# A change to a kernel

A Trainium2 kernel in Tile. Each change is traced through the code before it is run; then its result is given, and at the end why.

## The inputs

From the reference program:

~~~python
D_MODEL = 1024
BATCH = 1
SEQ = 512
DEPTH = 2
GRID_W = 64
CTX_LEN = 256
N_BRANCH = 4
MIX_W = D_MODEL // N_BRANCH
HEAD_DIM = 64
N_HEADS = MIX_W // HEAD_DIM
MLSTM_CHUNK = 128
DECAY_LORA = 32
ICLR_LORA = 32
GATE_LORA = 64
RWKV_GN_EPS = 64e-5
Q_LORA = 192
KV_LORA = 128
QK_NOPE = 64
QK_ROPE = 32
V_HEAD = HEAD_DIM
ROPE_BASE = 10000.0
Q_BLOCK = 128
LRU_C = 8.0
CONV_W = 4
LRU_BLOCKS = N_HEADS
LRU_BS = MIX_W // LRU_BLOCKS
D_FF = 4 * D_MODEL
ALPHA = (2 * DEPTH) ** 0.25
BETA = (8 * DEPTH) ** -0.25
LN_EPS = 1e-5
RMS_EPS = 1e-6
MLSTM_COLS = 4 * MIX_W + 4 * N_HEADS
RWKV_COLS = 3 * MIX_W + 2 * DECAY_LORA + 2 * ICLR_LORA + GATE_LORA
MLA_COLS = Q_LORA + KV_LORA + QK_ROPE
LRU_COLS = MIX_W
IN_WIDTHS = (N_BRANCH * D_MODEL, MLSTM_COLS, RWKV_COLS, MLA_COLS, LRU_COLS)
D_IN = N_BRANCH * D_MODEL + MLSTM_COLS + RWKV_COLS + MLA_COLS + LRU_COLS
kernel_name = 'hybrid_flow_trunk_mlstm_rwkv7_mla_rglru'
~~~

The reference program's inputs, by name, type and shape:

~~~text
x: float32 [1, 512, 1024]
c: float32 [1, 1024]
ctx: float32 [1, 256, 1024]
c_ctx: float32 [1024]
w_mod: float32 [2, 1024, 6144]
b_mod: float32 [2, 6144]
w_in: float32 [2, 1024, 6704]
mlstm_gate_b: float32 [2, 2, 2, 4]
mlstm_norm_g: float32 [2, 256]
rwkv_mu: float32 [2, 960]
rwkv_w0: float32 [2, 2, 256]
rwkv_w2: float32 [2, 2, 32, 256]
rwkv_a0: float32 [2, 2, 256]
rwkv_a2: float32 [2, 2, 32, 256]
rwkv_g2: float32 [2, 64, 256]
rwkv_kk: float32 [2, 256]
rwkv_ka: float32 [2, 256]
rwkv_rk: float32 [2, 4, 64]
rwkv_gn_g: float32 [2, 256]
mla_qn_g: float32 [2, 192]
mla_kvn_g: float32 [2, 128]
mla_wuq: float32 [2, 192, 384]
mla_wuk: float32 [2, 128, 256]
mla_wuv: float32 [2, 128, 256]
lru_conv_w: float32 [2, 4, 256]
lru_conv_b: float32 [2, 256]
lru_wa: float32 [2, 2, 4, 64, 64]
lru_ba: float32 [2, 2, 256]
lru_wx: float32 [2, 2, 4, 64, 64]
lru_bx: float32 [2, 2, 256]
lru_lambda: float32 [2, 2, 256]
w_branch: float32 [2, 4, 256, 1024]
w_out: float32 [2, 1024, 1024]
ln1_g: float32 [2, 1024]
ln1_b: float32 [2, 1024]
w_ff1: float32 [2, 1024, 4096]
w_ff2: float32 [2, 4096, 1024]
ln2_g: float32 [2, 1024]
ln2_b: float32 [2, 1024]
~~~

## The kernel

This version passes the check below. Parts that the changes do not touch are left out, as marked.

~~~python
from contextlib import ExitStack
import numpy as np
import concourse.bass as bass
import concourse.bacc as bacc
import concourse.tile as tile
from concourse import mybir
from concourse.bass_utils import run_bass_kernel_spmd
F32 = mybir.dt.float32
F32R = mybir.dt.float32r
BF16 = mybir.dt.bfloat16
AF = mybir.ActivationFunctionType
ALU = mybir.AluOpType
AX = mybir.AxisListType
PSUM = bass.MemoryType.PSUM
DRAM = bass.MemoryType.DRAM
D = 1024
NCTX = 256
NLAT = 512
T = NCTX + NLAT
DEPTH = 2
MIX = 256
ALPHA = (2 * DEPTH) ** 0.25
EXPMH = float(np.exp(-0.5))
VEC = {}
# ... lines 25 to 29 left out
]:
    VEC[_name] = (_n, _w)
    _n += _w
NVEC = _n
SMC = {}
# ... lines 35 to 38 left out
NSM = _n
CST = {}
_n = 0
for _name, _w in [
    ("ident", 128), ("bones", 128), ("ones", 128), ("msc", 256), ("lev", 160), ("id32", 32),
    ("rope", 769), ("rst64", 64 * 2 + 1), ("selmod", 2),
]:
    CST[_name] = (_n, _w)
    _n += _w
NCST = _n
IP = dict(r0=32, k0=33, v0=34, r1=35, k1=36, v1=37, wdad=38, cqgd=39, lru0=40, lru1=41, cq0=42, ckv=43, mix2=44,
          mq0=45, mk0=46, mv0=47, mo0=48, mq1=49, mk1=50, mv1=51, mo1=52)
NIP = 53
# ... lines 52 to 78 left out
def _swap(idx):
    return idx[8:16] + idx[0:8] + idx[24:32] + idx[16:24]
def _constants():
# ... lines 82 to 90 left out
    m1 = np.where(isrho, s >= t, s > t)
# ... lines 92 to 94 left out
    for l in range(5):
        b = 1 << l
        m = ((tt // b) ^ (ss // b)) == 1
        lev.append(np.where(m, -1.0 if l == 0 else 1.0, 0.0))
    put("lev", np.concatenate(lev, 1).astype(np.float32))
    put("id32", (tt == ss).astype(np.float32))
    rope = np.zeros((128, 769), np.float32)
    rope[0:64] = (np.arange(769) % 128 != 0).astype(np.float32)[None]
    q = 8
    inv = (1.0 / (np.float32(10000.0) ** (np.arange(q, dtype=np.float32) / np.float32(q)))).astype(np.float32)
    row = np.repeat(np.arange(NLAT // 64, dtype=np.float32), 64)
    col = np.tile(np.arange(64, dtype=np.float32), NLAT // 64)
    ar = (row[:, None] * inv).astype(np.float32)
    ac = (col[:, None] * inv).astype(np.float32)
    rope[64:96, 0:NLAT] = np.concatenate([np.cos(ar), np.cos(ar), np.cos(ac), np.cos(ac)], 1).T
    rope[96:128, 0:NLAT] = np.concatenate([-np.sin(ar), np.sin(ar), -np.sin(ac), np.sin(ac)], 1).T
    put("rope", rope)
    put("rst64", np.broadcast_to((np.arange(129) % 64 != 0).astype(np.float32)[None], (128, 129)))
    sel = np.zeros((4, 2), np.float32)
    sel[0, 0] = sel[2, 0] = 1.0
    sel[1, 1] = sel[3, 1] = 1.0
    put("selmod", sel)
    return c
def _kblocks(w):
    k, n = w.shape
    return w.reshape(k // 128, 128, n // 128, 128).transpose(2, 1, 0, 3)
def _layout(inp):
# ... lines 122 to 125 left out
    a["cc"] = np.stack([g["c"][0], g["c_ctx"]], 1).reshape(8, 128, 2).transpose(1, 0, 2)
    a["wmod"] = g["w_mod"].reshape(DEPTH, 2, 4, 128, 24, 256).transpose(0, 4, 1, 3, 2, 5)
    cols = _inproj_columns()
    win = np.zeros((DEPTH, NIP, 128, 8, 128), np.float32)
    for i in range(NIP):
        ix = np.array(cols[i])
# ... lines 132 to 140 left out
    def pv(name, arr):
        n = arr.shape[1] // 128
        vec[:, :, VEC[name][0]:VEC[name][0] + n] = arr.reshape(DEPTH, n, 128).transpose(0, 2, 1)
# ... lines 144 to 198 left out
    a["mml"] = np.concatenate([np.where(i[:, None] <= i[None, :], 0.0, -1e30),
                               np.where(i[:, None] >= i[None, :], 0.0, -1e30)], 1).astype(np.float32)
    return {k: np.ascontiguousarray(v) for k, v in a.items()}
GC = 2
A, B = slice(0, 64), slice(64, 128)
CTX, LAT = (0, NCTX), (NCTX, T)
NF, NK = 15, 19
RATE = (0.3, 2.0)
class Trunk:
    def __init__(self, tc, ins, out, dbg=None, depth=DEPTH, stop=None):
        self.tc, self.nc, self.ins, self.out = tc, tc.nc, ins, out
        self.dbg = dbg or {}
        self.depth = depth
        self.stop = stop
    def dump(self, name, ap):
        if name in self.dbg:
            self.nc.sync.dma_start(self.dbg[name], ap)
    def c(self, name, rows=slice(0, 128), a=0, b=None):
        o, w = CST[name]
        return self.cst[rows, o + a:o + (w if b is None else b)]
    def v(self, name, i=0, rows=slice(0, 128)):
        o = VEC[name][0] + i
        return self.vec[rows, o:o + 1]
    def dv(self, name, i=0, rows=slice(0, 128)):
        o = self.dvo[name] + i
        return self.dvec[rows, o:o + 1]
    def bias(self, val):
        i = self.bidx[val]
        return self.cbias[:, i:i + 1]
    def f(self, nm, shape=(128, T), dt=F32):
        return self.sp.tile(list(shape), dt, tag="f", name=nm, bufs=NF)
    def k(self, nm, shape=(128, T), dt=F32):
        return self.sp.tile(list(shape), dt, tag="k", name=nm, bufs=NK)
    def sbt(self, nm, shape, tag=None, bufs=1, dt=F32):
        return self.sp.tile(list(shape), dt, tag=tag or nm, name=nm, bufs=bufs)
    def fp(self, nm):
        return self.pp.tile([128, 512], F32, tag="fp", name=nm, bufs=2)
    def kp(self, nm):
        return self.pp.tile([128, 512], F32, tag="kp", name=nm, bufs=2)
    def split(self, hi, lo, src):
        self.nc.scalar.activation(hi, src, AF.Copy)
        self.nc.vector.tensor_tensor(lo, src, hi.bitcast(F32), op=ALU.subtract)
    def run(self):
        nc, tc = self.nc, self.tc
        with ExitStack() as ctx:
            pool = lambda name, **k: ctx.enter_context(tc.tile_pool(name=name, bufs=1, **k))
            self.cp = pool("const")
            self.wp = pool("weights")
            self.hp = pool("acts")
            self.sp = pool("slots")
            self.dram = pool("dram", space=DRAM)
            self.l = 0
            self.modulation()
            self.mods = [self.cp.tile([128, 48, 2], F32, name=f"mod{l}") for l in range(self.depth)]
            self.vecs = [self.cp.tile([128, NVEC], F32, name=f"vec{l}") for l in range(self.depth)]
            self.cst = self.cp.tile([128, NCST], F32, name="cst")
            self.cbias = self.cp.tile([128, 6], F32, name="cbias")
            self.bidx = {}
            for i, val in enumerate((1e-12, 1.0, 1e-5, 1e-6, 64e-5, 1e-5 / (ALPHA * ALPHA))):
                nc.vector.memset(self.cbias[:, i:i + 1], val)
                self.bidx[val] = i
            self.xd = self.dram.tile([128, 8, T], F32, name="xd")
            self.od = self.dram.tile([4, 128, 2, T], F32, name="od")
            self.rkv = self.dram.tile([128, 3, T], F32, name="rkv")
            self.su = self.dram.tile([2, 36, T], F32, name="su")
            for l in range(self.depth):
                self.layer(l)
                if self.stop is not None and self.stop[0] == l:
                    return
    def load_w(self, src, key=None):
        nc = self.nc
        if key is not None and key in self.wcache:
            return self.wcache[key]
        raw = self.wp.tile([128, 1024], F32, tag="wraw", bufs=2, name="wraw")
        nc.sync.dma_start(raw, src)
        hi = self.wp.tile([128, 1024], F32R, tag="whi", bufs=2, name="whi")
        lo = self.wp.tile([128, 1024], F32R, tag="wlo", bufs=2, name="wlo")
        self.split(hi, lo, raw)
        w = (hi.rearrange("p (k m) -> p k m", m=128), lo.rearrange("p (k m) -> p k m", m=128))
        self.wcache = dict(list(self.wcache.items())[-1:])
        self.wcache[key if key is not None else object()] = w
        return w
    wcache = {}
    def ps_full(self):
        return self.pp.tile([128, 1024], F32, tag="m2", name="m2", bufs=2 if self.full else 1), 256
    def ps_one(self, a0, wide=False):
        tags = (["m2"] if self.full else ["m1", "m1"]) + (["fp"] if wide else [])
        tags += ["m2"] if wide and not self.full else []
        tag = tags[self.rr % len(tags)]
        self.rr += 1
        n = {"m2": 2 if self.full else 1, "m1": 2, "fp": 2}[tag]
        t = self.pp.tile([128, 1024 if tag == "m2" else 512], F32, tag=tag, name=tag, bufs=n)
        return t[:, 0:512], -a0
    rr = 0
    def ps_for(self, rngs, wide=False):
        return self.ps_full() if len(rngs) == 2 else self.ps_one(rngs[0][0], wide)
    def ranges(self, full):
        return [CTX, LAT] if full else [LAT]
    pe = 0.0
    def mm(self, out, lhsT, rhs, start, stop):
        n = int(np.prod(out.shape[1:]))
        w = max(0.107, n * 0.00042) if rhs.dtype in (F32R, BF16) else max(0.107, n * 0.00168)
        self.pe += w * (1.0 if lhsT.shape[0] > 64 else 0.7)
        self.nc.tensor.matmul(out, lhsT=lhsT, rhs=rhs, start=start, stop=stop)
    def mm32(self, out, lhsT, rhs, row, col):
        self.pe += 0.035
        self.nc.tensor.matmul(out, lhsT=lhsT, rhs=rhs, start=True, stop=True, tile_position=(32 * row, 32 * col))
    def tr(self, out, src, ident):
        self.pe += 0.22
        self.nc.tensor.transpose(out, src, ident)
    def tick(self, latency=1.0):
        return latency
    def mm3(self, ps, off, w, ks, act, aks, rngs):
        nc = self.nc
        (whi, wlo), (ahi, alo) = w, act
        n = len(ks)
        for i, (k, ak) in enumerate(zip(ks, aks)):
            for j, (ww, aa) in enumerate(((whi, ahi), (whi, alo), (wlo, ahi))):
                for a, b in rngs:
                    self.mm(ps[:, a + off:b + off], lhsT=ww[:, k, :], rhs=aa[ak][:, a:b],
                                     start=(i == 0 and j == 0), stop=(i == n - 1 and j == 2))
    def mmf(self, ps, lhsT, rhs_fn, rngs, off, start=True, stop=True):
        for a, b in rngs:
            self.mm(ps[:, a + off:b + off], lhsT=lhsT, rhs=rhs_fn(a, b), start=start, stop=stop)
    def inproj(self, name, full):
        i = IP[name] if isinstance(name, str) else name
        w = self.load_w(self.ins["win"][self.l, i])
        ps, off = self.ps_for(self.ranges(full))
        self.mm3(ps, off, w, range(8), self.h, range(8), self.ranges(full))
        return ps, off
    def modulation(self):
        nc = self.nc
        ccs = self.cp.tile([128, 8, 2], F32, name="ccs")
        nc.sync.dma_start(ccs, self.ins["cc"])
        th = self.cp.tile([128, 8, 2], F32, name="ccth")
        nc.scalar.activation(th, ccs, AF.Tanh, scale=0.5)
        nc.vector.tensor_scalar(th, th, 0.5, 0.5, op0=ALU.mult, op1=ALU.add)
        nc.vector.tensor_tensor(ccs, th, ccs, op=ALU.mult)
        sr = self.cp.tile([128, 8, 128], F32R, name="ccsr")
        z = self.cp.tile([128, 128], F32, name="zeros")
        nc.gpsimd.memset(z, 0.0)
        nc.vector.tensor_copy(sr, z.unsqueeze(1).to_broadcast([128, 8, 128]))
        nc.vector.tensor_copy(sr[:, :, 0:2], ccs)
        nc.vector.tensor_tensor(sr[:, :, 2:4], ccs, sr[:, :, 0:2].bitcast(F32), op=ALU.subtract)
        self.sr = sr
    def mod_block(self, l, blk):
        nc = self.nc
        ps = self.fp("pmod")
        for half in range(2):
            hi, lo = self.load_w(self.ins["wmod"][l, blk, half])
            hi, lo = (z.rearrange("p (k a) m -> p k (a m)", a=2) for z in (hi, lo))
            for k in range(4):
                for j, w in enumerate((hi, lo)):
                    self.mm(ps[:, 0:256], lhsT=self.sr[:, 4 * half + k, :], rhs=w[:, k, :],
                                     start=(half == 0 and k == 0 and j == 0), stop=(half == 1 and k == 3 and j == 1))
        row = self.cp.tile([128, 256], F32, tag="modrow", name="modrow", bufs=2)
        nc.scalar.activation(row, ps[:, 0:256], AF.Copy)
        pq = self.fp("pq")
        for half in range(2):
            self.mm(pq[:, 2 * half:2 * half + 2], lhsT=row[:, 128 * half:128 * half + 128],
                    rhs=self.c("selmod"), start=True, stop=True)
        j = 2 * blk
        o = VEC["b_mod"][0] + j
        nc.vector.tensor_tensor(self.mods[l][:, j:j + 2, :], pq[:, 0:4].rearrange("p (a b) -> p a b", b=2),
                                self.vecs[l][:, o:o + 2].unsqueeze(2).to_broadcast([128, 2, 2]), op=ALU.add)
    def layer(self, l):
        nc, tc = self.nc, self.tc
        self.l = l
        full = self.full = l < DEPTH - 1
        with ExitStack() as ctx:
            self.pp = ctx.enter_context(tc.tile_pool(name=f"psum{l}", bufs=1, space=PSUM, reuse_waits="tile"))
            self.vec = self.vecs[l]
            self.mod = self.mods[l]
            if l == 0:
                nc.sync.dma_start(self.vecs[0], self.ins["vec"][0])
                nc.sync.dma_start(self.cst, self.ins["cst"])
                for blk in range(8):
                    self.mod_block(0, blk)
                for j in range(1, self.depth):
                    nc.sync.dma_start(self.vecs[j], self.ins["vec"][j])
            self.derived()
            if l == 0:
                self.first_h()
            self.todo = [(m, b) for m in range(l, self.depth) for b in range(24) if (m, b) not in self.moddone]
            self.moddone |= set(self.todo)
            self.mixers()
            if self.stop == (l, "mix"):
                return
            self.merge_last()
            self.post(l)
    moddone = {(0, b) for b in range(8)}
    def more_mod(self, n):
        for _ in range(min(n, len(self.todo))):
            self.mod_block(*self.todo.pop(0))
    def derived(self):
        nc = self.nc
        self.dvo = {}
        n = 0
        for nm, w in [("hmu", 8), ("omu", 8), ("w0h", 4), ("a0h", 4), ("kaA", 2), ("kaB", 2), ("bah", 4), ("bxh", 4),
                      ("sl", 4), ("slh", 4), ("mngh", 2), ("tmp", 12), ("hs1", 16), ("hb1", 16), ("hs2", 16), ("hb2", 16),
                      ("gm1", 16), ("gm2", 16)]:
            self.dvo[nm] = n
            n += w
        self.dvec = self.cp.tile([128, n], F32, tag="dvec", name="dvec", bufs=2)
        V = lambda nm: self.vec[:, VEC[nm][0]:VEC[nm][0] + VEC[nm][1]]
        Dv = lambda nm, w: self.dvec[:, self.dvo[nm]:self.dvo[nm] + w]
        self.Dv2 = lambda nm: Dv(nm, 16).rearrange("p (a b) -> p a b", b=2)
        ts = lambda o, i, a, b: nc.vector.tensor_scalar(o, i, a, b, op0=ALU.mult, op1=ALU.add)
        ts(Dv("hmu", 8), V("mu"), 0.5, 0.0)
        ts(Dv("omu", 8), V("mu"), -1.0, 1.0)
        ts(Dv("w0h", 4), V("w0"), 0.5, 0.0)
        ts(Dv("a0h", 4), V("a0"), 0.5, 0.0)
        ts(Dv("kaA", 2), V("ka"), -0.5, 1.0)
        ts(Dv("kaB", 2), V("ka"), 0.5, 0.0)
        ts(Dv("bah", 4), V("ba"), 0.5, 0.0)
        ts(Dv("bxh", 4), V("bx"), 0.5, 0.0)
        ts(Dv("mngh", 2), V("mng"), 0.5, 0.0)
        t = Dv("tmp", 12)
        nc.vector.scalar_tensor_tensor(t[:, 0:4], V("lam"), -1.0, V("lam"), op0=ALU.mult, op1=ALU.min)
        nc.scalar.activation(t[:, 4:8], t[:, 0:4], AF.Exp)
        nc.scalar.activation(t[:, 8:12], t[:, 4:8], AF.Ln, bias=self.bias(1.0))
        nc.vector.tensor_scalar(t[:, 0:4], V("lam"), -1.0, 0.0, op0=ALU.mult, op1=ALU.max)
        nc.vector.tensor_tensor(t[:, 0:4], t[:, 0:4], t[:, 8:12], op=ALU.add)
        ts(Dv("sl", 4), t[:, 0:4], 8.0, 0.0)
        ts(Dv("slh", 4), t[:, 0:4], 4.0, 0.0)
    def norm_scales(self, which):
        nc = self.nc
        if which == 1:
            m, sh, sc, gt = self.mod, 24, 32, 16
        else:
            m, sh, sc, gt = (self.mods[self.l + 1] if self.l + 1 < self.depth else None), 0, 8, 40
        gm = self.Dv2(f"gm{which}")
        nc.vector.tensor_scalar(gm, self.mod[:, gt:gt + 8, :], 1.0 / ALPHA, 0.0, op0=ALU.mult, op1=ALU.add)
        if m is None:
            return
        V = lambda nm: self.vec[:, VEC[nm][0]:VEC[nm][0] + 8].unsqueeze(2).to_broadcast([128, 8, 2])
        g, b = self.Dv2(f"hs{which}"), self.Dv2(f"hb{which}")
        nc.vector.tensor_scalar(g, m[:, sc:sc + 8, :], 1.0, 1.0, op0=ALU.mult, op1=ALU.add)
        nc.vector.tensor_tensor(b, g, V(f"ln{which}_b"), op=ALU.mult)
        nc.vector.tensor_tensor(b, b, m[:, sh:sh + 8, :], op=ALU.add)
        nc.vector.tensor_tensor(g, g, V(f"ln{which}_g"), op=ALU.mult)
    def new_h(self):
        t = lambda nm: [self.hp.tile([128, T], F32R, tag="h", name=nm, bufs=16) for _ in range(8)]
        self.h = (t("hhi"), t("hlo"))
    def first_h(self):
        nc = self.nc
        sc = self.Dv2("hs2")
        nc.vector.tensor_scalar(sc, self.mod[:, 8:16, :], 1.0, 1.0, op0=ALU.mult, op1=ALU.add)
        self.new_h()
        for k in range(8):
            xt = self.f("xt")
            nc.sync.dma_start(xt, self.ins["xT"][:, k, :])
            h32 = self.f("h32")
            for (a, b), j in ((LAT, 0), (CTX, 1)):
                nc.vector.tensor_scalar(h32[:, a:b], xt[:, a:b], sc[:, k, j:j + 1], self.mod[:, k, j:j + 1],
                                        op0=ALU.mult, op1=ALU.add)
            self.split(self.h[0][k], self.h[1][k], h32)
    def mixers(self):
        nc = self.nc
        self.cqgd = self.k("cqgd")
        if self.l == 0:
            self.mml = self.cp.tile([128, 2, 128], F32, name="mml")
            nc.sync.dma_start(self.mml, self.ins["mml"].rearrange("p (d k) -> p d k", d=2))
        self.smr = self.k("smr")
        nc.sync.dma_start(self.smr, self.ins["sm"][self.l, :, 0:768])
        threads = [[self.rwkv(), 0.0, RATE[0]], [self.foreground(), 0.0, RATE[1]]]
        filler = self.filler()
        now = 0.0
        self.pe = 0.0
        while threads or filler:
            ready = [t for t in threads if t[1] <= now]
            if ready:
                t = ready[0]
                try:
                    latency = next(t[0])
                    now += self.pe
                    t[1] = now + latency * t[2]
                except StopIteration:
                    threads.remove(t)
            elif filler:
                try:
                    next(filler)
                    now += self.pe
                except StopIteration:
                    filler = None
            else:
                now = min(t[1] for t in threads)
            self.pe = 0.0
    def foreground(self):
        yield from self.lru()
        yield from self.mla()
        yield from self.mlstm()
        self.z = [None] * 8
        for n in (3, 2, 0):
            yield from self.gates(n, n == 3)
    def filler(self):
        yield from self.second_pair()
        while self.todo:
            self.more_mod(1)
            yield
    def store_o(self, n, t, o):
        self.nc.sync.dma_start(self.od[n, :, t, :] if self.full else self.od[n, :, t, 256:768],
                               o if self.full else o[:, 256:768])
        self.dump(f"o{n}{t}_{self.l}", o)
    def gates(self, n, first):
        nc = self.nc
        full = self.full
        q0 = 0 if full else 256
        R = self.ranges(full)
        ohi, olo = [None] * 2, [None] * 2
        for t in range(2):
            ot = self.f("ot")
            nc.sync.dma_start(ot[:, q0:T], self.od[n, :, t, q0:T])
            ohi[t], olo[t] = self.f("ohi", dt=F32R), self.f("olo", dt=F32R)
            self.split(ohi[t][:, q0:T], olo[t][:, q0:T], ot[:, q0:T])
        for dt in range(8):
            raw = self.wp.tile([128, 256], F32, tag="wbraw", bufs=2, name="wbraw")
            nc.sync.dma_start(raw, self.ins["wbr"][self.l, n, dt])
            hi = self.wp.tile([128, 256], F32R, tag="wbhi", bufs=2, name="wbhi")
            lo = self.wp.tile([128, 256], F32R, tag="wblo", bufs=2, name="wblo")
            self.split(hi, lo, raw)
            wb = tuple(z.rearrange("p (k m) -> p k m", m=128) for z in (hi, lo))
            ps, off = self.inproj(8 * n + dt, full)
            th = self.f("gth")
            nc.scalar.activation(th[:, q0:T], ps[:, q0 + off:T + off], AF.Tanh, scale=0.5)
            ps, off = self.ps_for(R)
            self.mm3(ps, off, wb, range(2), (ohi, olo), range(2), R)
            if first:
                self.z[dt] = self.f("z")
            dst = self.z[dt] if first else th
            nc.vector.scalar_tensor_tensor(dst[:, q0:T], th[:, q0:T], 1.0, ps[:, q0 + off:T + off], op0=ALU.add, op1=ALU.mult)
            if not first:
                nc.gpsimd.tensor_tensor(self.z[dt][:, q0:T], self.z[dt][:, q0:T], th[:, q0:T], op=ALU.add)
            yield self.tick()
    def merge_last(self):
        nc = self.nc
        q0 = 0 if self.full else 256
        self.zs = ([], [])
        for dt, _ in enumerate(self.gates(1, False)):
            al = self.k if dt < 5 else self.f
            hi, lo = al("zhi", dt=F32R), al("zlo", dt=F32R)
            z = self.z[dt]
            nc.scalar.activation(hi[:, q0:T], z[:, q0:T], AF.Copy, scale=0.5)
            nc.vector.scalar_tensor_tensor(lo[:, q0:T], z[:, q0:T], 0.5, hi[:, q0:T].bitcast(F32),
                                           op0=ALU.mult, op1=ALU.subtract)
            self.zs[0].append(hi)
            self.zs[1].append(lo)
        self.z = None
    def post(self, l):
        nc = self.nc
        full = self.full
        q0 = 0 if full else 256
        allr = self.ranges(full)
        groups = [(LAT, 0), (CTX, 1)] if full else [((256, 512), 0), ((512, 768), 0)]
        nredo = 3 if full else 5
        while self.todo:
            self.more_mod(1)
        self.norm_scales(1)
        self.norm_scales(2)
        x = []
        for et in range(8):
            x.append(self.f("x"))
            nc.sync.dma_start(x[et][:, q0:T], self.ins["xT"][:, et, q0:T] if l == 0 else self.xd[:, et, q0:T])
        def proj(srcs, act, which, last):
            gm = self.Dv2(f"gm{which}")
            if last:
                self.new_h_next = None
            gens = []
            for gi, (rng, col) in enumerate(groups if last else [(None, None)]):
                ets = list(range(8))
                if gi == 1:
# ... lines 570 to 590 left out
        for _ in gens[0]:
            pass
        def ff1(q, i, fa, rr):
            w = self.load_w(self.ins["wf1"][l, 8 * q + i], ("1", q, i))
            ps, off = self.ps_for(rr, True)
            self.mm3(ps, off, w, range(8), self.h, range(8), rr)
            a, b = rr[0][0], rr[-1][1]
            rl = self.k("rl")
            nc.scalar.activation(rl[:, a:b], ps[:, a + off:b + off], AF.Relu)
            nc.gpsimd.tensor_tensor(rl[:, a:b], rl[:, a:b], rl[:, a:b], op=ALU.mult)
            self.split(fa[0][i][:, a:b], fa[1][i][:, a:b], rl[:, a:b])
# ... lines 602 to 622 left out
    def stats(self, rng):
        return [self.k("s1"), self.k("s2"), rng]
    def add_stat(self, s, x, n):
        a, b = s[2]
        e = n % 2
        eng = (self.nc.gpsimd, self.nc.vector)[e]
        if n < 2:
            s.append(x)
        elif n < 4:
            eng.tensor_tensor(s[e][:, a:b], s[3 + e][:, a:b], x[:, a:b], op=ALU.add)
        else:
            eng.tensor_tensor(s[e][:, a:b], s[e][:, a:b], x[:, a:b], op=ALU.add)
    def layer_norm(self, x, s, rng, col, which):
# ... lines 636 to 639 left out
        R = slice(a, b)
        nxt = which == 1 or l + 1 < self.depth
        ps = self.fp("pmu")[:, 0:n]
# ... lines 643 to 654 left out
        ps = self.fp("pvar")[:, 0:n]
# ... lines 656 to 680 left out
    def lru(self):
        nc = self.nc
        f3 = self.f
        W = [(0, 256), (256, 768)]
        for t in range(2):
            ps, off = self.inproj(f"lru{t}", True)
            up = f3("lrup", (128, 773))
            nc.gpsimd.memset(up[:, 0:2], 0.0)
            nc.gpsimd.memset(up[:, 258:260], 0.0)
            nc.gpsimd.memset(up[:, 772:773], 0.0)
            lw = f3("lruw")
            nc.sync.dma_start(lw[:, 0:512], self.ins["lruw"][self.l, :, 512 * t:512 * t + 512])
            nc.scalar.activation(up[:, 2:258], ps[:, 256:512], AF.Copy)
            nc.scalar.activation(up[:, 260:772], ps[:, 512:1024], AF.Copy)
            yield self.tick()
            xc = f3("xc")
            for (a, b), o in (((0, 256), 0), ((256, 768), 2)):
                nc.vector.tensor_scalar(xc[:, a:b], up[:, a + o:b + o], self.v("conv_w", t), self.v("conv_b", t),
                                        op0=ALU.mult, op1=ALU.add)
                for j in range(1, 4):
                    nc.vector.scalar_tensor_tensor(xc[:, a:b], up[:, a + o + j:b + o + j], self.v("conv_w", 2 * j + t),
                                                   xc[:, a:b], op0=ALU.mult, op1=ALU.add)
            hs = []
            for d in range(2):
                g = []
                for gi in range(2):
                    c0 = (d * 2 + gi) * 128
                    ps, off = self.ps_full()
                    self.mmf(ps, lw[:, c0:c0 + 128], lambda a, b: xc[:, a:b], W, off)
                    th = f3("lth")
                    nc.scalar.activation(th, ps[:, 256:1024], AF.Tanh, bias=self.dv(("bah", "bxh")[gi], 2 * d + t), scale=0.5)
                    g.append(th)
                s = f3("ls")
                nc.vector.tensor_scalar(s, g[0], self.dv("slh", 2 * d + t), self.dv("slh", 2 * d + t), op0=ALU.mult, op1=ALU.add)
                tq = f3("ltq")
                nc.scalar.activation(tq, s, AF.Tanh)
                a_ = f3("la")
                nc.scalar.activation(a_, s, AF.Exp, scale=-1.0)
                nc.vector.tensor_scalar(tq, tq, 1e-18, None, op0=ALU.max)
                l1 = f3("ll1")
                nc.scalar.activation(l1, tq, AF.Ln, scale=2.0)
                nc.scalar.activation(tq, tq, AF.Ln, bias=self.bias(1.0))
                nc.vector.tensor_tensor(l1, l1, tq, op=ALU.subtract)
                nc.scalar.activation(l1, l1, AF.Exp, scale=0.5)
                nc.vector.scalar_tensor_tensor(tq, g[1], 1.0, xc, op0=ALU.add, op1=ALU.mult)
                nc.vector.scalar_tensor_tensor(tq, tq, 0.5, l1, op0=ALU.mult, op1=ALU.mult)
                hh = f3("lh")
                if d == 0:
                    nc.vector.tensor_tensor_scan(hh, a_, tq, 0.0, op0=ALU.mult, op1=ALU.add)
                else:
                    nc.vector.tensor_tensor_scan(hh[:, 0:256][:, ::-1], a_[:, 0:256][:, ::-1], tq[:, 0:256][:, ::-1],
                                                 0.0, op0=ALU.mult, op1=ALU.add)
                    nc.vector.tensor_tensor_scan(hh[:, 256:768][:, ::-1], a_[:, 256:768][:, ::-1],
                                                 tq[:, 256:768][:, ::-1], hh[:, 0:1], op0=ALU.mult, op1=ALU.add)
                hs.append(hh)
                yield self.tick()
            nc.vector.tensor_tensor(hs[0], hs[0], hs[1], op=ALU.add)
            self.store_o(3, t, hs[0])
            yield self.tick()
    def mla(self):
        nc = self.nc
        full = self.full
        f3 = self.f
        R = self.ranges(full)
        q0 = 0 if full else 256
        W = self.ranges(True)
        w1, w2 = f3("mlaw1"), f3("mlaw2")
        nc.sync.dma_start(w1, self.ins["sm"][self.l, :, 768:1536])
        nc.sync.dma_start(w2, self.ins["sm"][self.l, :, 1536:2304])
        def rms(parts, n, g, rngs, lo):
            sq = f3("sq")
            ps, off = self.ps_for(rngs)
# ... lines 753 to 763 left out
        A = slice(0, 128)
        L = slice(0, 64)
        ps, off = self.inproj("ckv", True)
# ... lines 767 to 770 left out
        ps, off = self.inproj("cq0", full)
# ... lines 772 to 775 left out
        ps, off = self.inproj("mix2", True)
# ... lines 777 to 845 left out
    def rope(self, ps, off, dst, rngs):
        nc = self.nc
        P, S = slice(64, 96), slice(96, 128)
        if len(rngs) == 2:
            nc.scalar.activation(dst[P, 0:256], ps[P, off:off + 256], AF.Copy)
        lat = slice(256 + off, 768 + off)
        tmp = self.f("frope")[:, 0:NLAT]
        nc.vector.tensor_tensor(dst[P, 256:768], ps[P, lat], self.c("rope", P, 0, NLAT), op=ALU.mult)
        nc.vector.tensor_tensor(tmp[P], ps[S, lat], self.c("rope", S, 0, NLAT), op=ALU.mult)
        nc.vector.tensor_tensor(dst[P, 256:768], dst[P, 256:768], tmp[P], op=ALU.add)
    def mlstm(self):
        nc = self.nc
        full = self.full
        f3 = self.f
        G = slice(0, 36)
        W = self.ranges(True)
# ... lines 862 to 897 left out
        m1 = c6(m[R1], 0)
# ... lines 899 to 925 left out
    def mlstm_pair(self, pair, tk):
        nc = self.nc
        full = self.full
        f3 = self.f
        W = self.ranges(True)
        q0 = 0 if full else 256
        c0 = q0 // 128
        fp = self.fp
        ps, off = self.inproj(f"mk{pair}", True)
# ... lines 935 to 937 left out
        ps, off = self.inproj(f"mv{pair}", True)
# ... lines 939 to 944 left out
        for src, dst in ((k, kt), (v, vt)):
# ... lines 946 to 954 left out
        ps, off = self.inproj(f"mq{pair}", full)
# ... lines 956 to 958 left out
        ps, off = self.inproj(f"mo{pair}", full)
# ... lines 960 to 1064 left out
        yield self.tick()
    def shifted(self, name, idx, dst, full=True, tmp=None):
        nc = self.nc
        tmp = tmp or self.k
        ps, off = self.inproj(name, full)
        pad = tmp("kpad", (128, 772))
        lo = 0 if full else 256
# ... lines 1072 to 1083 left out
        nc.vector.tensor_tensor(dst[:, 256:768], dst[:, 256:768], tmp[:, 257:769], op=ALU.add)
    def rwkv(self):
        nc = self.nc
        full = self.full
        lo = 0 if full else 256
        wd = self.k("kwdad")
        for p in range(2):
            r, k, v = self.k("kr"), self.k("kk"), self.k("kv")
            if p == 0:
                self.shifted("r0", 0, r, full)
                yield 8.0
                self.shifted("cqgd", 7, self.cqgd, full)
                nc.scalar.activation(self.cqgd[B, lo:T], self.cqgd[B, lo:T], AF.Tanh, scale=0.5)
                nc.vector.tensor_scalar(self.cqgd[B, lo:T], self.cqgd[B, lo:T], 0.5, 0.5, op0=ALU.mult, op1=ALU.add)
                yield 8.0
                self.shifted("wdad", 6, wd)
                for d in range(2):
                    x = slice(64 * d, 64 * d + 32)
                    nc.scalar.activation(wd[x], wd[x], AF.Tanh)
                yield 8.0
                self.shifted("k0", 1, k)
                yield 8.0
                self.shifted("v0", 2, v)
                yield 8.0
            else:
                for i, (t, a) in enumerate(((r, lo), (k, 0), (v, 0))):
                    nc.sync.dma_start(t[:, a:T], self.rkv[:, i, a:T])
                yield 5.0
            yield from self.rwkv_pair(p, wd, r, k, v)
    def second_pair(self):
        nc = self.nc
        for i, nm in enumerate(("r1", "k1", "v1")):
            f = self.full or i > 0
            lo = 0 if f else 256
            t = self.f("rkv")
            self.shifted(nm, 3 + i, t, f, self.f)
            nc.sync.dma_start(self.rkv[:, i, lo:T], t[:, lo:T])
            yield self.tick()
    def rwkv_pair(self, p, wd, r, k, v):
        nc = self.nc
        full = self.full
        W = self.ranges(True)
        R = self.ranges(full)
        q0 = 0 if full else 256
        t3 = self.k
        kp = self.kp
        def bones(x, a, b, lhsT=None):
            ps = kp("kpw")[:, 0:b - a]
            self.mm(ps, lhsT=self.c("bones") if lhsT is None else lhsT, rhs=x[:, a:b], start=True, stop=True)
            return ps
# ... lines 1134 to 1148 left out
        S = self.sbt("kS", [128, 2, 64], bufs=2)
# ... lines 1150 to 1153 left out
        for i in range(ng):
# ... lines 1155 to 1158 left out
            for st in range(GC):
                S = self.rwkv_step(un, plan[i], (st, GC - 1 - st), y, S, full or i >= ngc, written,
# ... lines 1161 to 1183 left out
    def rwkv_prep(self, p, pos, wd, r, k, v, kk, un, prev, last):
        nc = self.nc
        N2 = 2 * GC
        NT = 64 * GC
# ... lines 1188 to 1191 left out
        def both(ap):
            return ap.rearrange("p (w t) -> p w t", t=NT)[:, w0:stop:step, :].rearrange("p d (c k) -> p d c k", k=64)
        kp = self.kp
        gs = [self.k("kg") for _ in range(4)]
        tA, tB, tC = (self.k("kt") for _ in range(3))
        wide = lambda t: t[:, 0:128 * N2].rearrange("p (n k) -> p n k", k=128)
# ... lines 1198 to 1200 left out
        KR, SA, SB, BT = (wide(t) for t in gs)
# ... lines 1202 to 1204 left out
        BK = wide(tC)
# ... lines 1206 to 1215 left out
        nc.vector.tensor_tensor_scan(dk(c)[:, 0], self.c("rst64", a=0, b=NT), dk(lw)[:, 0], 0.0, op0=ALU.mult, op1=ALU.add)
        nc.vector.tensor_tensor_scan(dk(c)[:, 1][:, ::-1], self.c("rst64", a=1, b=NT + 1)[:, ::-1], dk(lw)[:, 1][:, ::-1], 0.0,
                                     op0=ALU.mult, op1=ALU.add)
# ... lines 1219 to 1235 left out
        nc.vector.tensor_tensor(dc(c), dc(c), m.unsqueeze(3).to_broadcast([128, 2, GC, 64]), op=ALU.subtract)
# ... lines 1237 to 1290 left out
        V, VT, P = (small(tB, i) for i in range(3))
        Q = [slice(32 * q, 32 * q + 32) for q in range(4)]
        U = (SA, SA, SB, SB)
        half = lambda q: slice(32 * (q % 2), 32 * (q % 2) + 32)
# ... lines 1295 to 1339 left out
    def rwkv_step(self, u, pos, ci, y, S, need_y, written, last):
        nc = self.nc
        kp = self.kp
        cd = [d * GC + ci[d] for d in range(2)]
        s3 = lambda ap: ap[:, 0:128].rearrange("p (a b) -> p a b", b=64)
        sel = lambda ap: ap[:, cd[0]:cd[1] + 1:cd[1] - cd[0], :]
        WA, WB = u["WA"], u["WB"]
# ... lines 1347 to 1351 left out
        X_ = self.sbt("kX", [128, 2, 64], bufs=2)
        nc.vector.tensor_tensor(X_, sel(u["I"]), s3(px), op=ALU.add)
        pq = kp("kpq")
# ... lines 1355 to 1359 left out
        nc.scalar.activation(sel(WB)[B], s3(pq)[B], AF.Copy, scale=-1.0)
# ... lines 1361 to 1388 left out
_OUT = (128, 8, NLAT)
def kernel(**inputs):
    arrays = _layout(inputs)
    nc = bacc.Bacc("TRN2", target_bir_lowering=False, num_devices=1)
    ins = {k: nc.dram_tensor(k, v.shape, F32, kind="ExternalInput").ap() for k, v in arrays.items()}
    out = nc.dram_tensor("out", _OUT, F32, kind="ExternalOutput").ap()
    with tile.TileContext(nc) as tc:
        Trunk(tc, ins, out).run()
    r = run_bass_kernel_spmd(nc, [arrays], core_ids=[0])
    o = np.asarray(r.results[0]["out"])
    return np.ascontiguousarray(o.transpose(2, 1, 0).reshape(1, NLAT, D))
~~~

## The check

Each version is built for the chip and then run in the instruction-level simulator with its race detector on. The run must end, and the outputs must be finite and agree with the reference within bounds. A version can fail by a data race, a semaphore race, a deadlock, NaN or inf, wrong values, a read of memory that it has not written, or a refusal by the build. The simulator fills memory that was never written with NaN and refuses most reads of bytes that still belong to an earlier tile. Tile gives a tile its slot at its first write; tiles of one tag take their slots in the order in which the code first writes them, while other ready work may be reordered; a deadlock over slots is found when the kernel is built.

## Change 1, to the kernel above

~~~diff
--- before.py
+++ after.py
@@ -41,7 +41,7 @@
 _n = 0
 for _name, _w in [
     ("ident", 128), ("bones", 128), ("ones", 128), ("msc", 256), ("lev", 160), ("id32", 32),
-    ("rope", 769), ("rst64", 64 * 2 + 1), ("selmod", 2),
+    ("rope", 769), ("rst64", 64 * 2 + 1), ("selmod", 8),
 ]:
     CST[_name] = (_n, _w)
     _n += _w
@@ -110,9 +110,10 @@
     rope[96:128, 0:NLAT] = np.concatenate([-np.sin(ar), np.sin(ar), -np.sin(ac), np.sin(ac)], 1).T
     put("rope", rope)
     put("rst64", np.broadcast_to((np.arange(129) % 64 != 0).astype(np.float32)[None], (128, 129)))
-    sel = np.zeros((4, 2), np.float32)
-    sel[0, 0] = sel[2, 0] = 1.0
-    sel[1, 1] = sel[3, 1] = 1.0
+    sel = np.zeros((128, 8), np.float32)
+    for b in range(4):
+        sel[32 * b, 2 * b] = sel[32 * b + 2, 2 * b] = 1.0
+        sel[32 * b + 1, 2 * b + 1] = sel[32 * b + 3, 2 * b + 1] = 1.0
     put("selmod", sel)
     return c
 def _kblocks(w):
@@ -202,8 +203,11 @@
 GC = 2
 A, B = slice(0, 64), slice(64, 128)
 CTX, LAT = (0, NCTX), (NCTX, T)
-NF, NK = 15, 19
-RATE = (0.3, 2.0)
+NF, NK = 16, 19
+NW = 3, 2
+NB = 2
+PACE = ((0.15, 2, 1), (0.15, 2, 1))
+MODS = 24
 class Trunk:
     def __init__(self, tc, ins, out, dbg=None, depth=DEPTH, stop=None):
         self.tc, self.nc, self.ins, self.out = tc, tc.nc, ins, out
@@ -235,9 +239,9 @@
         return self.pp.tile([128, 512], F32, tag="fp", name=nm, bufs=2)
     def kp(self, nm):
         return self.pp.tile([128, 512], F32, tag="kp", name=nm, bufs=2)
-    def split(self, hi, lo, src):
+    def split(self, hi, lo, src, eng=None):
         self.nc.scalar.activation(hi, src, AF.Copy)
-        self.nc.vector.tensor_tensor(lo, src, hi.bitcast(F32), op=ALU.subtract)
+        (eng or self.nc.vector).tensor_tensor(lo, src, hi.bitcast(F32), op=ALU.subtract)
     def run(self):
         nc, tc = self.nc, self.tc
         with ExitStack() as ctx:
@@ -260,35 +264,35 @@
             self.xd = self.dram.tile([128, 8, T], F32, name="xd")
             self.od = self.dram.tile([4, 128, 2, T], F32, name="od")
             self.rkv = self.dram.tile([128, 3, T], F32, name="rkv")
+            self.zd = self.dram.tile([128, 8, T], F32, name="zd")
             self.su = self.dram.tile([2, 36, T], F32, name="su")
             for l in range(self.depth):
                 self.layer(l)
                 if self.stop is not None and self.stop[0] == l:
                     return
-    def load_w(self, src, key=None):
+    def load_w(self, src, key=None, eng=None):
         nc = self.nc
         if key is not None and key in self.wcache:
             return self.wcache[key]
-        raw = self.wp.tile([128, 1024], F32, tag="wraw", bufs=2, name="wraw")
+        raw = self.wp.tile([128, 1024], F32, tag="wraw", bufs=NW[0], name="wraw")
         nc.sync.dma_start(raw, src)
-        hi = self.wp.tile([128, 1024], F32R, tag="whi", bufs=2, name="whi")
-        lo = self.wp.tile([128, 1024], F32R, tag="wlo", bufs=2, name="wlo")
-        self.split(hi, lo, raw)
+        lo = self.wp.tile([128, 1024], F32R, tag="wlo", bufs=NW[1], name="wlo")
+        hi = self.wp.tile([128, 1024], F32R, tag="whi", bufs=NW[1], name="whi")
+        self.split(hi, lo, raw, eng)
         w = (hi.rearrange("p (k m) -> p k m", m=128), lo.rearrange("p (k m) -> p k m", m=128))
         self.wcache = dict(list(self.wcache.items())[-1:])
         self.wcache[key if key is not None else object()] = w
         return w
     wcache = {}
     def ps_full(self):
-        return self.pp.tile([128, 1024], F32, tag="m2", name="m2", bufs=2 if self.full else 1), 256
+        return self.pp.tile([128, 1024], F32, tag="m2", name="m2", bufs=2), 256
     def ps_one(self, a0, wide=False):
-        tags = (["m2"] if self.full else ["m1", "m1"]) + (["fp"] if wide else [])
-        tags += ["m2"] if wide and not self.full else []
+        tags = ("m2", "fp", "m2", "kp") if wide else ("m2", "m2", "fp") if self.gating else ("m2",)
         tag = tags[self.rr % len(tags)]
         self.rr += 1
-        n = {"m2": 2 if self.full else 1, "m1": 2, "fp": 2}[tag]
-        t = self.pp.tile([128, 1024 if tag == "m2" else 512], F32, tag=tag, name=tag, bufs=n)
+        t = self.pp.tile([128, 1024 if tag == "m2" else 512], F32, tag=tag, name=tag, bufs=2)
         return t[:, 0:512], -a0
+    gating = False
     rr = 0
     def ps_for(self, rngs, wide=False):
         return self.ps_full() if len(rngs) == 2 else self.ps_one(rngs[0][0], wide)
@@ -334,33 +338,50 @@
         nc.scalar.activation(th, ccs, AF.Tanh, scale=0.5)
         nc.vector.tensor_scalar(th, th, 0.5, 0.5, op0=ALU.mult, op1=ALU.add)
         nc.vector.tensor_tensor(ccs, th, ccs, op=ALU.mult)
-        sr = self.cp.tile([128, 8, 128], F32R, name="ccsr")
-        z = self.cp.tile([128, 128], F32, name="zeros")
-        nc.gpsimd.memset(z, 0.0)
-        nc.vector.tensor_copy(sr, z.unsqueeze(1).to_broadcast([128, 8, 128]))
+        self.sr = self.cp.tile([128, 256], F32R, name="ccsr")
+        z = self.f("zeros")
+        nc.gpsimd.memset(z[:, 0:256], 0.0)
+        nc.vector.tensor_copy(self.sr, z[:, 0:256])
+        sr = self.sr[:, 96:128].rearrange("p (k m) -> p k m", m=4)
         nc.vector.tensor_copy(sr[:, :, 0:2], ccs)
         nc.vector.tensor_tensor(sr[:, :, 2:4], ccs, sr[:, :, 0:2].bitcast(F32), op=ALU.subtract)
-        self.sr = sr
-    def mod_block(self, l, blk):
-        nc = self.nc
-        ps = self.fp("pmod")
-        for half in range(2):
-            hi, lo = self.load_w(self.ins["wmod"][l, blk, half])
-            hi, lo = (z.rearrange("p (k a) m -> p k (a m)", a=2) for z in (hi, lo))
-            for k in range(4):
-                for j, w in enumerate((hi, lo)):
-                    self.mm(ps[:, 0:256], lhsT=self.sr[:, 4 * half + k, :], rhs=w[:, k, :],
-                                     start=(half == 0 and k == 0 and j == 0), stop=(half == 1 and k == 3 and j == 1))
-        row = self.cp.tile([128, 256], F32, tag="modrow", name="modrow", bufs=2)
-        nc.scalar.activation(row, ps[:, 0:256], AF.Copy)
-        pq = self.fp("pq")
-        for half in range(2):
-            self.mm(pq[:, 2 * half:2 * half + 2], lhsT=row[:, 128 * half:128 * half + 128],
-                    rhs=self.c("selmod"), start=True, stop=True)
-        j = 2 * blk
-        o = VEC["b_mod"][0] + j
-        nc.vector.tensor_tensor(self.mods[l][:, j:j + 2, :], pq[:, 0:4].rearrange("p (a b) -> p a b", b=2),
-                                self.vecs[l][:, o:o + 2].unsqueeze(2).to_broadcast([128, 2, 2]), op=ALU.add)
+        self.todo = [(m, b) for m in range(self.depth) for b in range(24)]
+        self.modq = []
+    def more_mod(self, n):
+        nc = self.nc
+        for _ in range(min(n, len(self.todo))):
+            l, blk = self.todo.pop(0)
+            b = blk % 4
+            ps = self.fp("pmod")
+            for half in range(2):
+                hi, lo = self.load_w(self.ins["wmod"][l, blk, half])
+                hi, lo = (z.rearrange("p (k a) m -> p k (a m)", a=2) for z in (hi, lo))
+                for k in range(4):
+                    o = 96 + 16 * half + 4 * k - 32 * b
+                    for j, w in enumerate((hi, lo)):
+                        self.mm(ps[:, 0:256], lhsT=self.sr[:, o:o + 128], rhs=w[:, k, :],
+                                start=(half == 0 and k == 0 and j == 0), stop=(half == 1 and k == 3 and j == 1))
+            self.end_mod()
+            if b == 0:
+                self.modrow = self.cp.tile([128, 256], F32, tag="modrow", name="modrow", bufs=2)
+            rows = slice(32 * b, 32 * b + 4) if b else slice(0, 128)
+            nc.scalar.activation(self.modrow[rows], ps[rows, 0:256], AF.Copy)
+            if b == 3:
+                self.modq.append((l, blk - 3, self.modrow))
+    def end_mod(self):
+        nc = self.nc
+        for l, blk, row in self.modq:
+            pq = self.fp("pq")
+            for half in range(2):
+                self.mm(pq[:, 8 * half:8 * half + 8], lhsT=row[:, 128 * half:128 * half + 128], rhs=self.c("selmod"),
+                        start=True, stop=True)
+            j = 2 * blk
+            o = VEC["b_mod"][0] + j
+            nc.vector.tensor_tensor(self.mods[l][:, j:j + 8, :].rearrange("p (b a) v -> p b a v", a=2),
+                                    pq[:, 0:16].rearrange("p (a b v) -> p b a v", a=2, v=2),
+                                    self.vecs[l][:, o:o + 8].rearrange("p (b a) -> p b a", a=2).unsqueeze(3)
+                                    .to_broadcast([128, 4, 2, 2]), op=ALU.add)
+        self.modq = []
     def layer(self, l):
         nc, tc = self.nc, self.tc
         self.l = l
@@ -372,24 +393,18 @@
             if l == 0:
                 nc.sync.dma_start(self.vecs[0], self.ins["vec"][0])
                 nc.sync.dma_start(self.cst, self.ins["cst"])
-                for blk in range(8):
-                    self.mod_block(0, blk)
+                self.more_mod(8)
+                self.end_mod()
                 for j in range(1, self.depth):
                     nc.sync.dma_start(self.vecs[j], self.ins["vec"][j])
             self.derived()
             if l == 0:
                 self.first_h()
-            self.todo = [(m, b) for m in range(l, self.depth) for b in range(24) if (m, b) not in self.moddone]
-            self.moddone |= set(self.todo)
             self.mixers()
             if self.stop == (l, "mix"):
                 return
             self.merge_last()
             self.post(l)
-    moddone = {(0, b) for b in range(8)}
-    def more_mod(self, n):
-        for _ in range(min(n, len(self.todo))):
-            self.mod_block(*self.todo.pop(0))
     def derived(self):
         nc = self.nc
         self.dvo = {}
@@ -448,11 +463,10 @@
         for k in range(8):
             xt = self.f("xt")
             nc.sync.dma_start(xt, self.ins["xT"][:, k, :])
-            h32 = self.f("h32")
             for (a, b), j in ((LAT, 0), (CTX, 1)):
-                nc.vector.tensor_scalar(h32[:, a:b], xt[:, a:b], sc[:, k, j:j + 1], self.mod[:, k, j:j + 1],
+                nc.vector.tensor_scalar(xt[:, a:b], xt[:, a:b], sc[:, k, j:j + 1], self.mod[:, k, j:j + 1],
                                         op0=ALU.mult, op1=ALU.add)
-            self.split(self.h[0][k], self.h[1][k], h32)
+            self.split(self.h[0][k], self.h[1][k], xt)
     def mixers(self):
         nc = self.nc
         self.cqgd = self.k("cqgd")
@@ -461,61 +475,65 @@
             nc.sync.dma_start(self.mml, self.ins["mml"].rearrange("p (d k) -> p d k", d=2))
         self.smr = self.k("smr")
         nc.sync.dma_start(self.smr, self.ins["sm"][self.l, :, 0:768])
-        threads = [[self.rwkv(), 0.0, RATE[0]], [self.foreground(), 0.0, RATE[1]]]
-        filler = self.filler()
+        self.z = []
+        pace = PACE[0 if self.full else 1]
+        threads = [[self.rwkv(), 0.0, pace[0]], [self.foreground(), 0.0, pace[1]], [self.filler(), 0.0, pace[2]]]
         now = 0.0
-        self.pe = 0.0
-        while threads or filler:
+        while threads:
             ready = [t for t in threads if t[1] <= now]
-            if ready:
-                t = ready[0]
-                try:
-                    latency = next(t[0])
-                    now += self.pe
-                    t[1] = now + latency * t[2]
-                except StopIteration:
-                    threads.remove(t)
-            elif filler:
-                try:
-                    next(filler)
-                    now += self.pe
-                except StopIteration:
-                    filler = None
-            else:
+            if not ready:
                 now = min(t[1] for t in threads)
+                continue
+            t = ready[0]
             self.pe = 0.0
+            try:
+                latency = next(t[0])
+                now += self.pe
+                t[1] = now + latency * t[2]
+            except StopIteration:
+                threads.remove(t)
     def foreground(self):
+        self.lru_done = False
         yield from self.lru()
+        self.lru_done = True
         yield from self.mla()
         yield from self.mlstm()
-        self.z = [None] * 8
-        for n in (3, 2, 0):
-            yield from self.gates(n, n == 3)
+        for n in (2, 0):
+            yield from self.gates(n)
     def filler(self):
         yield from self.second_pair()
-        while self.todo:
+        n = MODS if self.full else 99
+        while self.todo and n > 0 and not self.lru_done:
             self.more_mod(1)
-            yield
+            n -= 1
+            yield self.tick()
+        while not self.lru_done:
+            yield 10.0
+        yield from self.gates(3, True)
+        while self.todo and n > 0:
+            self.more_mod(1)
+            n -= 1
+            yield self.tick()
     def store_o(self, n, t, o):
         self.nc.sync.dma_start(self.od[n, :, t, :] if self.full else self.od[n, :, t, 256:768],
                                o if self.full else o[:, 256:768])
         self.dump(f"o{n}{t}_{self.l}", o)
-    def gates(self, n, first):
+    def gates(self, n, first=False):
         nc = self.nc
         full = self.full
         q0 = 0 if full else 256
         R = self.ranges(full)
         ohi, olo = [None] * 2, [None] * 2
         for t in range(2):
+            ohi[t], olo[t] = self.f("ohi", dt=F32R), self.f("olo", dt=F32R)
             ot = self.f("ot")
             nc.sync.dma_start(ot[:, q0:T], self.od[n, :, t, q0:T])
-            ohi[t], olo[t] = self.f("ohi", dt=F32R), self.f("olo", dt=F32R)
             self.split(ohi[t][:, q0:T], olo[t][:, q0:T], ot[:, q0:T])
         for dt in range(8):
             raw = self.wp.tile([128, 256], F32, tag="wbraw", bufs=2, name="wbraw")
             nc.sync.dma_start(raw, self.ins["wbr"][self.l, n, dt])
-            hi = self.wp.tile([128, 256], F32R, tag="wbhi", bufs=2, name="wbhi")
-            lo = self.wp.tile([128, 256], F32R, tag="wblo", bufs=2, name="wblo")
+            lo = self.wp.tile([128, 256], F32R, tag="wblo", bufs=NB, name="wblo")
+            hi = self.wp.tile([128, 256], F32R, tag="wbhi", bufs=NB, name="wbhi")
             self.split(hi, lo, raw)
             wb = tuple(z.rearrange("p (k m) -> p k m", m=128) for z in (hi, lo))
             ps, off = self.inproj(8 * n + dt, full)
@@ -523,18 +541,20 @@
             nc.scalar.activation(th[:, q0:T], ps[:, q0 + off:T + off], AF.Tanh, scale=0.5)
             ps, off = self.ps_for(R)
             self.mm3(ps, off, wb, range(2), (ohi, olo), range(2), R)
+            nc.vector.scalar_tensor_tensor(th[:, q0:T], th[:, q0:T], 1.0, ps[:, q0 + off:T + off], op0=ALU.add, op1=ALU.mult)
             if first:
-                self.z[dt] = self.f("z")
-            dst = self.z[dt] if first else th
-            nc.vector.scalar_tensor_tensor(dst[:, q0:T], th[:, q0:T], 1.0, ps[:, q0 + off:T + off], op0=ALU.add, op1=ALU.mult)
-            if not first:
+                nc.sync.dma_start(self.zd[:, dt, q0:T], th[:, q0:T])
+            else:
+                if len(self.z) == dt:
+                    self.z.append(self.f("z"))
+                    nc.sync.dma_start(self.z[dt][:, q0:T], self.zd[:, dt, q0:T])
                 nc.gpsimd.tensor_tensor(self.z[dt][:, q0:T], self.z[dt][:, q0:T], th[:, q0:T], op=ALU.add)
             yield self.tick()
     def merge_last(self):
         nc = self.nc
         q0 = 0 if self.full else 256
         self.zs = ([], [])
-        for dt, _ in enumerate(self.gates(1, False)):
+        for dt, _ in enumerate(self.gates(1)):
             al = self.k if dt < 5 else self.f
             hi, lo = al("zhi", dt=F32R), al("zlo", dt=F32R)
             z = self.z[dt]
@@ -551,8 +571,7 @@
         allr = self.ranges(full)
         groups = [(LAT, 0), (CTX, 1)] if full else [((256, 512), 0), ((512, 768), 0)]
         nredo = 3 if full else 5
-        while self.todo:
-            self.more_mod(1)
+        self.end_mod()
         self.norm_scales(1)
         self.norm_scales(2)
         x = []
~~~

### Trace

1. Inventory, in diff order.
 - `selmod` goes from 2 to 8 columns and becomes a (128, 8) array.
 - NF goes 15→16; NW, NB, PACE and MODS replace RATE.
 - `split` and `load_w` take an engine argument; `wraw` gets 3 slots.
 - A DRAM tile `zd` is added.
 - PSUM tags: `m2` always has 2 slots, `m1` is gone, and wide requests rotate over m2, fp, m2, kp.
 - `ccsr` becomes [128, 256], with zeros taken from an `f` slot.
 - `more_mod`/`end_mod` pack four blocks into one `modrow`.
 - `first_h` works in place.
 - `mixers` runs three threads; gates(3) moves to the filler and passes through `zd`.
 - `post` calls `end_mod` instead of draining `todo`.

2. PSUM sum. `m2` is 1024 fp32 = 4 KiB = 2 banks; two slots take 4 banks. `fp` takes 2 and `kp` takes 2. The total is 8 of 8 banks in both layers, so it fits. A 512-wide `kp` or `fp` tile returned as `t[:, 0:512], -a0` holds a LAT range of 512 columns exactly.

3. Does the sliding window put each block on its rows? Data for contraction tile q = 4·half+k sits in `sr` columns 96+4q to 99+4q. The window starts at `o = 96 + 16 * half + 4 * k - 32 * b`, so the data lands on output rows 32b to 32b+3. First: b=0, half=0, k=0 gives o=96. Last for b=0: half=1, k=3 gives o=124, end 252 ≤ 256. For b=3, half=0, k=0, o=0. Neighbouring q columns fall on other rows, such as 32b+4, and leave finite garbage there. Every lhsT byte is written: the copy of `z[:, 0:256]` covers all 256 columns before the two overlays.

4. Does that garbage reach a result? For b=0 all 128 rows of `modrow` are written; for b=1,2,3 rows 32b to 32b+3 are overwritten, with start partitions 32, 64, 96. `selmod` is nonzero only at rows 32b+{0,2} (column 2b) and 32b+{1,3} (column 2b+1). Rows 0 and 2 carry the high and low parts of one vector, rows 1 and 3 those of the other. The remaining rows meet zeros and are finite, so nothing leaks. How `put` stores the array is left out, but 128 rows is the shape used for its other entries.

5. Unpacking in `end_mod`. `pq[:, 8*half + 2*b + v]` must go to `mods[j + 2b + half, v]`. The output view is `(b a) v -> b a v` with a=2, and the source view is `(a b v) -> b a v`, so a is half. These agree. For blk=20, j=40, the slice is 40:48, the end of 48. Operands: one PSUM input, one SBUF input, three free dimensions; three free dimensions with a broadcast also appear in `dc(c)` with a [128, 2, GC, 64] broadcast. Both `start=True` matmuls finish their own columns; the second clears status bits but not data, as the PSUM page of the Trainium skill says, and nothing accumulates later.

6. Are all modulation columns ready when read? `more_mod(8)` issues blocks 0 to 7; block 4's call flushes group 0 and the explicit `end_mod` flushes group 4. `first_h` reads 0:16, which are then written. Layer 0's filler issues exactly MODS=24 more: (0,8..23) and (1,0..7). `post` flushes and reads columns up to 48 of layer 0 and 0:16 of layer 1. Layer 1 has 16 left, n=99, and the `while threads` loop does not end until the filler ends. 32 is a multiple of 4, so no group is split between layers. `vecs[1]` is loaded before any layer-1 block. `modrow` has two slots: the old row is read in `end_mod` before the new one's first write.

7. Could `zd` be read before it is written in program order? `gates(2)` loads `self.zd[:, dt, q0:T]`; the writer is the filler's `gates(3)`, and no flag joins them. Only the virtual clock does. The filler waits with `yield 10.0`, then ticks at 1; foreground ticks at 2 and is preferred when ready, as is rwkv. After lru, foreground must pass through mla and mlstm first. An rwkv step of PE time under 2 leaves foreground unready and lets the filler run, about once per foreground step. Gates(3) needs 8 steps, one ahead per dt. The yields of mla, mlstm and rwkv_pair are partly left out, so the count is not closed. The printed lines show two whole mixers in between, which leans toward safety. `store_o` of both lru tiles precedes `lru_done`, so the gates(3) inputs exist.

8. `rkv` for rwkv's p=1 is written by `second_pair`, three filler steps. The filler was also last in precedence earlier, and all of pair 0 lies in between. `lru_done` is set False by foreground before the filler's first step, since foreground is ready earlier at time 0.

9. `f` slots. lru peaks at lw, xc, hs0, g0, g1, s, tq, a, l1, hh = 10 and holds 3 at yields. gates(3) holds 4 plus ot or th. gates(2) alone needs 4+8+1 = 13. If gates(2) and gates(3) overlapped fully, 4+4+8+1 = 17 would exceed 16, but z grows by dt and gates(3) frees its four after its dt 7. mla and mlstm counts beside gates(3) are left out; they stay open.

10. `fp`: in code order `pq` is now written while `pmod` is still live, so both slots can be in use. In lru no `fp` is held, and the gates shown use only m2 (`gating` is False). mlstm's hold across its yields is left out.

11. Space. Growth is one `f` slot of about 3.1 KiB and 4096 bytes of `wraw`; `ccsr` falls 3072 and `zeros` 512. Net is near 3.7 KB. The printed total comes close to 208 KiB, but NVEC and other tiles are left out, so it cannot be formed.

12. In-place code: `th` as input and output with PSUM as second input, and `xt` with a tensor_scalar at identical addresses, have no shifted overlap. `load_w` still writes hi before lo. z's gpsimd add touches SBUF only.

13. Weighing. Nothing printed produces a definite fault; packing, indices, counts and banks agree. The riskiest access is the `zd` load, closed as far as visible by mla and mlstm standing between `self.lru_done = True` and gates(2). Remaining risks, a slot deadlock and SBUF space, rest on unseen lines. The forecast is a pass.

Verdict before the run: it passes the check (chance of passing: 70 in 100).

### Result

The version passed the check.

## Why change 1 passed

A near version read memory that it had not written, or went out of bounds:

~~~text
RuntimeError: Attempt to read data for sbuf tensor mod1_82 (id: 11) accessed memory that's uninitialized
~~~

From that version to this one:

~~~diff
--- before.py
+++ after.py
@@ -207,6 +207,6 @@
 NW = 3, 2
 NB = 2
-PACE = ((0.3, 2, 1), (0.3, 2, 1))
-MODS = 20
+PACE = ((0.15, 2, 1), (0.15, 2, 1))
+MODS = 24
 class Trunk:
     def __init__(self, tc, ins, out, dbg=None, depth=DEPTH, stop=None):
~~~

The weak spot is the removed drain. Before, `post` ran `while self.todo: self.more_mod(1)`; now it calls only `self.end_mod()`. How many modulation blocks exist by then is therefore set by the budget `MODS` in `filler`.

In layer 0, `norm_scales(2)` takes `self.mods[self.l + 1]` and reads columns 0:8 (`sh`) and 8:16 (`sc`). Each block supplies two columns, so blocks (1,0) to (1,7) are needed. `self.more_mod(8)` issues eight. The filler's two loops share `n`, and the mixers loop runs until the filler ends, so exactly `MODS` more follow. With `MODS = 24` the total is 32: all 24 blocks of layer 0 and (1,0) to (1,7). Thirty-two is a multiple of four, so `end_mod` flushes every group.

The near version had `MODS = 20`: 28 blocks, ending at (1,3). Columns 8:16 of `mod1`, the tensor in the message, had no writer before that read; blocks (1,4) to (1,7) were left to layer 1's filler. The reading instruction is likely `nc.vector.tensor_scalar(g, m[:, sc:sc + 8, :], ...)`; the message does not name it. `PACE` also differs, but it moves only the order of steps, not the count. The rule, that a version can fail by a read of memory that it has not written, is in the check, and the refusal of this read is in the message; the counts come from the code.

On a chip. No chip run of this version is shown, and a pass in the simulator leaves that open.

The trace in hindsight. Step 6 decided it: it counted 24 filler blocks, ending at (1,7), and matched them to columns 0:16 of layer 1, of which the near version lacked 8:16. Step 9's lru peak of 10 is an overcount: `g[0]` and `s` are read for the last time before `hh` is first written, so the ten are not all live at once; the forecast did not rest on it. Step 13 ranked the `zd` load as the riskiest access instead; no printed run failed there.

The pass settles, for this build and schedule, the open doubts of steps 7 and 9 to 11: gates(3) precedes the `zd` loads, the slots of `f` and `fp` do not deadlock, and SBUF space suffices. Those steps rested partly on left-out lines of mla, mlstm and rwkv_pair, so they were leanings and not proofs.

To carry over. When a drain-everything loop is replaced by a fixed budget of deferred work, count the blocks issued before each reader, the next layer's parameters included, and check that the last group is flushed.
